# A change to a kernel

A Trainium2 kernel in raw Bass. Each change is traced through the code before it is run; then its result is given, and at the end why.

## The inputs

From the reference program:

~~~python
D_MODEL = 2048
BATCH = 1
SEQ = 256
DEPTH = 1
BLOCK = 128
N_BRANCH = 4
BRANCH_W = D_MODEL // 4
A_HEADS = 4
A_HD = BRANCH_W // (2 * A_HEADS)
B_WIDTH = BRANCH_W
B_BLOCKS = 8
B_CONV = 4
B_C = 8.0
C_HEADS = 4
C_HD = BRANCH_W // C_HEADS
D_HEADS = 8
D_KV = 2
D_GROUP = D_HEADS // D_KV
D_HD = BRANCH_W // D_HEADS
WINDOW = 128
D_FF = -(-8 * D_MODEL // (3 * 256)) * 256
IN_SIZES = (
    2 * A_HEADS * A_HD, 2 * A_HEADS * A_HD, 2 * A_HEADS * A_HD,
    B_WIDTH, B_WIDTH,
    C_HEADS * C_HD, C_HEADS * C_HD, C_HEADS * C_HD, C_HEADS,
    D_HEADS * D_HD, D_KV * D_HD, D_KV * D_HD,
    N_BRANCH * D_MODEL,
)
IN_COLS = sum(IN_SIZES)
RMS_EPS = 1e-6
NEG_INF = -1e30
BLK = 128
EPS = 1e-6
NEG = -1e30
TINY = 1e-30
FORCE = 1e4
A_DILATIONS = (1, 4, 16)
A_WINDOWS = (128, 512, 2048)
A_GROUPS = 3
A_HD_2 = 128
B_HEADS = 16
B_KV = 2
B_REP = B_HEADS // B_KV
B_HD = 64
CMP_LEN = 32
CMP_STRIDE = 16
CMP_HIDDEN = 128
SLC_LEN = 64
N_SEL = 16
WIN = 512
N_BRANCH_2 = 2
def setup_inputs(seed=0):
    out = dict(first_inputs(seed))
    for name, value in second_inputs(seed + 1).items():
        if name != "x":
            out[name + "_2"] = value
    return out
def setup_inputs(seed=0):
    import zlib
    import numpy as np
    out = dict(_drawn_inputs(seed))
    spreads = {}
    factors = {'b_gate': 5.916,
     'diff_lk1': 2.735,
     'diff_lq2': 2.823,
     'diff_subln': 3.683,
     'lru_ba': 8.0,
     'lru_bx': 8.0,
     'swa_sinks': 8.0,
     'norm_ffn': 2.813,
     'norm_mix_2': 6.435,
     'pe_cmp_k_2': 8.0,
     'norm_x_2': 8.0,
     'norm_mem_2': 8.0,
     'norm_ffn_2': 34.68,
     'norm_final_2': 32.313}
    for name, (base, spread) in spreads.items():
        noise = np.random.default_rng([zlib.crc32(name.encode()), seed]).standard_normal(out[name].shape)
        drawn = base * np.exp(spread * noise) if base else spread * noise
        out[name] = jnp.asarray(drawn.astype(out[name].dtype))
    for name, factor in factors.items():
        out[name] = (out[name] * factor).astype(out[name].dtype)
    return out
~~~

## The kernel

This version passes the check below. Parts that the changes do not touch are left out, as marked.

~~~python
from contextlib import ExitStack, contextmanager
from collections import defaultdict
import math
import numpy as np
import concourse.bass as bass
from concourse import mybir
F32 = mybir.dt.float32
BF16 = mybir.dt.bfloat16
F32R = mybir.dt.float32r
I32 = mybir.dt.int32
U32 = mybir.dt.uint32
ALU = mybir.AluOpType
ACT = mybir.ActivationFunctionType
AX = mybir.AxisListType
P = 128
D = 2048
T = 256
KC = D // P
# ... lines 19 to 21 left out
EPS = 1e-6
# ... lines 23 to 81 left out
    for half in range(2):
# ... lines 83 to 88 left out
        self.engine, self.sems, self.found = engine, sems, found
# ... lines 90 to 92 left out
    def at(self, key, more=0):
        v = self.n[key] + more
        per = self.per.get(key, 0)
        return v if self.turn is None or not per else self.turn * per + v
    def up(self, key):
        self.n[key] += 1
        self.last = key
        return self.sems[key], 1
    def next(self, key, unit=1):
        self.n["got " + key] += 1
        v = self.at("got " + key)
        return self.sems[key], v * unit
    def own(self):
        return self.sems[self.last], self.at(self.last)
# ... lines 107 to 128 left out
def hold(eng, sem, value):
    if not isinstance(value, int) or value > 0:
        eng.wait_ge(sem, value)
LOOP_COUNTS = {
# ... lines 133 to 141 left out
    "ACT ffn": {"hi": 8, "got land0": 1, "got land1": 1, "got land2": 1, "got land3": 1, "free_a1": 1, "free_a0": 1, "gate_ready": 2},
# ... lines 143 to 146 left out
    "ACT u1": {"hi": 16, "got land0": 2, "got land1": 2, "got land2": 2, "got land3": 2, "free_a1": 4, "free_a0": 4, "gate_ready": 8, "got gate_free": 8},
# ... lines 148 to 157 left out
def build(nc, dram, out):
# ... lines 159 to 162 left out
    with ctx:
        S = {}
        def sem(*keys):
            for key in keys:
                S[key] = ctx.enter_context(nc.semaphore(key))
        sem("params_in", "x_in0", "x_in1", "x_in2", "x_in3", "mem_in", "gates_in", "small_in", "keys_in", "mem_free", "wk_in", "wv_in", "out_done0", "out_done1", "out_done2", "out_done3", "ones_ready", "table_ready")
        sem(*[f"land{s}" for s in range(RING)])
        sem("hi", "lo", "begun")
        for b in range(8):
            sem(*[f"{what}_{e}{b}" for what in ("full", "free") for e in "av"])
        sem("act", "dve", "pool")
        sem("xh_ready", "xl_ready", "sq_ready", "tmp_ready", "h_ready", "src_ready", "rs_var", "rs_std")
        sem("scored", "exped", "normed", "gate_ready", "gate_free", "conv_ready", "small_hi", "small_lo")
# ... lines 176 to 182 stand in the diff
            skip = (rest - nc.sbuf_base) % period
            if skip:
                sb("skip_" + name, [P, skip // 4])
        ps = ctx.enter_context(nc.psum_tensor("ps", [P, 8, 512], F32))
        hT = sb("hT", [P, KC, T])
# ... lines 188 to 190 left out
        xh, xl = x2[:, :, 0, :], x2[:, :, 1, :]
        raw = sb("raw", [P, RING, D])
# ... lines 193 to 205 left out
        rstd = sb("rstd", [P, T])
# ... lines 207 to 212 left out
        def at(name, kb, shape, dt=F32):
            size = int(np.prod(shape[1:])) * (2 if dt == BF16 else 4)
            assert kb * 1024 + size <= arena_bytes, (name, kb, size, arena_bytes)
            return nc.alloc_sbuf_tensor_at(name, shape, dt, offset=arena0 + int(kb * 1024))
        y2 = at("y2", 0, [P, 16, 2, T], F32R)
        yh, yl = y2[:, :, 0, :], y2[:, :, 1, :]
        tmp = at("tmp", 32, [P, KC, T])
        xc = at("xc", 32, [P, 4, T])
        gg = at("gg", 36, [P, 4, T])
        rr = at("rr", 40, [P, 4, T])
        ii = at("ii", 44, [P, 4, T])
        wab = at("wab", 48, [P, 2, 4, P])
# ... lines 225 to 230 stand in the diff
        ks = at("ks", 51, [P, 3, T])
        vs = at("vs", 54, [P, 6, 2, P])
        nd2 = at("nd2", 60, [P, 3, 2, T])
        triu = at("triu", 66, [P, 2, T])
        gln = at("gln", 68, [P, P])
# ... lines 236 to 277 left out
        e1t = rstd
# ... lines 279 to 287 left out
        keysT = at("keysT", 82, [P, 2, P])
# ... lines 289 to 303 left out
        def p_col(name, j=0, n=1):
            o, w = PARAMS[name]
            return par[:, o + j:o + j + n]
# ... lines 307 to 323 left out
        block = ctx.enter_context(nc.Block())
        @block.sync
        def _(sp):
            k = Counts("SP", S, found)
            sp.dma_start(par[:], dram["params"]).then_inc(S["params_in"], 16)
# ... lines 329 to 336 stand in the diff
                if not isinstance(ordinal, int) or ordinal >= RING:
                    sp.wait_ge(S["hi"], 2 * ordinal - 2 * RING + 2)
                    sp.wait_ge(S["lo"], 2 * ordinal - 2 * RING + 2)
                src = dram[tensor]
                if isinstance(first, tuple):
                    t0, n, c0, c1 = first
                    src = src[t0:t0 + n, :, c0:c1].rearrange("t p w -> p t w")
                    sp.dma_start(raw[:, slot, :].rearrange("p (t w) -> p t w", t=n), src).then_inc(S[f"land{slot}"], 16)
                    return
                idx = first + (step * turn if step else 0)
                src = src[idx] if isinstance(idx, int) else src[bass.ds(idx, 1)].rearrange("o p w -> (o p) w")
                sp.dma_start(raw[:, slot, 0:width], src).then_inc(S[f"land{slot}"], 16)
            for name, turns, chunks in stream:
                n = len(chunks)
# ... lines 351 to 356 stand in the diff
                        for j in range(n):
                            send(chunks[j], i, i * n + (sent + j), (sent + j) % RING)
                sent += turns * n
            for q in range(4):
                sp.wait_ge(S["out_ready"], q + 1)
                sp.dma_start(out[:, 4 * q:4 * q + 4, :], tmp[:, 4 * q:4 * q + 4, :]).then_inc(S[f"out_done{q}"], 16)
            for q in range(4):
                sp.wait_ge(S[f"out_done{q}"], 16)
        @block.tensor
        def _(pe):
            k = Counts("PE", S, found)
            mm = nc.tensor.matmul
            fresh = []
# ... lines 370 to 381 left out
                pe.wait_ge(S["hi"], k.at("begun", 1))
                return k.n["begun"] % 4
            def low():
                pe.wait_ge(S["lo"], k.at("begun"))
            def begin(ins, first):
# ... lines 387 to 394 stand in the diff
                reserve(b)
                o = reg(b)
                for kc0 in range(0, KC, 8):
                    j = high()
                    for kc in range(kc0, kc0 + 8):
                        quarter(kc)
                        c = slice(kc % 8 * P, (kc % 8 + 1) * P)
                        begin(mm(o, wh[:, j, c], x_h[:, kc, :], start=kc == 0, stop=False), kc % 8 == 0)
                        mm(o, wh[:, j, c], x_l[:, kc, :], start=False, stop=False)
                    if spare is not None and kc0 == 8 * spare_at:
                        reserve(spare)
                        wide(j, spare)
                    low()
                    for kc in range(kc0, kc0 + 8):
                        c = slice(kc % 8 * P, (kc % 8 + 1) * P)
                        m = mm(o, wl[:, j, c], x_h[:, kc, :], start=False, stop=kc == KC - 1)
                m.then_inc(*k.up(f"full_{reader}{b}"))
                fresh.clear()
# ... lines 413 to 417 left out
            def parts_T(parts):
                kc = 0
                for b, y0, nk in parts:
                    reserve(b)
                    o = reg(b)
                    for n in range(nk):
                        if kc % 8 == 0:
                            j = unit()
                        c = slice(kc % 8 * P, (kc % 8 + 1) * P)
                        begin(mm(o, wh[:, j, c], yh[:, y0 + n, :], start=n == 0, stop=False), kc % 8 == 0)
                        mm(o, wh[:, j, c], yl[:, y0 + n, :], start=False, stop=False)
                        m = mm(o, wl[:, j, c], yh[:, y0 + n, :], start=False, stop=n == nk - 1)
                        kc += 1
# ... lines 431 to 438 left out
            def rows(first, last):
                x = k.n["got xkl_ready"] % 2
                pe.wait_ge(*k.next("xkl_ready"))
                for t0 in range(0, KC, 8):
                    j = high()
                    for t in range(t0, t0 + 8):
                        o = ps[:, t // 2, (t % 2) * T:(t % 2 + 1) * T]
                        c = slice(t % 8 * P, (t % 8 + 1) * P)
# ... lines 447 to 454 left out
                    for t in range(t0, t0 + 8):
                        o = ps[:, t // 2, (t % 2) * T:(t % 2 + 1) * T]
                        c = slice(t % 8 * P, (t % 8 + 1) * P)
# ... lines 458 to 470 left out
            def sum_squares(b=0, parts=(tmp[:, 0:8], tmp[:, 8:16])):
                reserve(b)
                for q in range(4):
                    pe.wait_ge(*k.next("sq_ready"))
                    for kc in range(4 * q, 4 * q + 4):
                        m = mm(reg(b), ones[:], parts[kc // 8][:, kc % 8, :], start=kc == 0, stop=kc == KC - 1)
                m.then_inc(*k.up(f"full_v{b}"))
            def normed_x():
                fresh.extend([k.next("xl_ready") for q in range(4)])
            def small_mm(b, width, wh_s, wl_s):
                reserve(b)
                pe.wait_ge(*k.next("small_lo"))
                for kc in range(KC):
                    c, o = slice(kc * width, (kc + 1) * width), ps[0:width, b, 0:T]
                    mm(o, wh_s[:, c], xh[:, kc, :], start=kc == 0, stop=False)
                    mm(o, wh_s[:, c], xl[:, kc, :], start=False, stop=False)
                    m = mm(o, wl_s[:, c], xh[:, kc, :], start=False, stop=kc == KC - 1)
# ... lines 488 to 506 left out
                for m in maps:
                    reserve(2 + m)
                    for n, (i, kt) in enumerate(BLOCKS[:n_blocks]):
                        ins = nc.tensor.transpose(ps[:, 2 + m, n * P:(n + 1) * P],
                                                  pr[:, m, i, kt * P:(kt + 1) * P], ident[:])
                    ins.then_inc(*k.up(f"full_a{2 + m}"))
# ... lines 513 to 531 stand in the diff
                turn_V(0, 4)
                tile_T(0)
                fill_gate(4 * h)
                staged(0)
                for m in range(2):
                    qk(2 + m, qs[:, 0], ks[:, 0], 64 * m, 64 * m + 64)
# ... lines 538 to 555 left out
            def less_cum(o):
                for st in range(2):
                    m = mm(o, cumq[:, 16 + st:17 + st].to_broadcast([P, P]), triu[:, st, :],
# ... lines 559 to 806 left out
            pe.wait_ge(S["keys_in"], 16)
# ... lines 808 to 856 left out
        def _(act):
            k = Counts("ACT", S, found)
            f = nc.scalar.activation
            def own():
                act.wait_ge(*k.own())
            def take(b):
                act.wait_ge(S[f"full_a{b}"], k.at(f"free_a{b}", 1))
            def flag(key):
                own()
                f(small[:, 60:61], ones[:, 0:1], ACT.Copy).then_inc(*k.up(key))
            def half(free=False, width=HW):
                u = k.n["hi"]
                ring = u // 2 % RING
                if u % 2 == 0:
                    act.wait_ge(*k.next(f"land{ring}", 16))
                if not free and u >= 4:
                    hold(act, S["begun"], k.at("hi", -2))
                c = u % 2 * HW
                f(wh[:, u % 4, 0:width], raw[:, ring, c:c + width], ACT.Copy).then_inc(*k.up("hi"))
            def split(free=False, width=HW):
                half()
                half(free, width)
            def done(b, meanwhile=None):
                half()
                if meanwhile is not None:
                    meanwhile()
                take(b)
                half(True)
            def gate(n, j, meanwhile=None):
                b = 0 if j % 2 else 1
                done(b, meanwhile)
                f(gt1[:, j % 8, :], reg(b), ACT.Sigmoid, bias=p_col("b_gate", KC * n + j)).then_inc(*k.up(f"free_a{b}"))
# ... lines 889 to 896 left out
            def done_v(b, count):
                half()
                act.wait_ge(S[f"full_v{b}"], count)
                half(True)
            def xsplit(src, n, begun):
                x = k.n["xkh_ready"] % 2
                hold(act, S["begun"], begun)
                f(xkh[:, x, :], dyn(src, n), ACT.Copy).then_inc(*k.up("xkh_ready"))
# ... lines 905 to 928 left out
            def norm(src, arrived=None, parts=True):
                for q in range(4):
                    c = slice(4 * q, 4 * q + 4)
                    if arrived is None:
                        act.wait_ge(*k.next("h_ready"))
                    elif q < len(arrived):
                        act.wait_ge(*arrived[q])
                    f(tmp[:, c, :], src[:, c, :], ACT.Square).then_inc(*k.up("sq_ready"))
                act.wait_ge(*k.next("rs_var"))
                f(rstd[:], rstd[:], ACT.Sqrt).then_inc(*k.up("rs_std"))
                if parts:
                    for q in range(4):
                        c = slice(4 * q, 4 * q + 4)
                        act.wait_ge(*k.next("tmp_ready"))
                        f(xh[:, c, :], tmp[:, c, :], ACT.Copy).then_inc(*k.up("xh_ready"))
            def evac(b, dst, scale=None):
                take(b)
                src = ps[:, b, 0:T]
                if scale is None:
                    f(dst, src, ACT.Copy).then_inc(*k.up(f"free_a{b}"))
                else:
                    f(dst, src, ACT.Copy, scale=scale).then_inc(*k.up(f"free_a{b}"))
# ... lines 951 to 959 left out
                        ins.then_inc(*k.up("exped" if last else "act"))
            def probs_out(maps, n_blocks=3):
                for m in maps:
                    take(2 + m)
                    w = n_blocks * P
# ... lines 965 to 974 stand in the diff
            act.wait_ge(*k.next("lam_b"))
# ... lines 976 to 988 stand in the diff
                f(aa[:, ct, :], rr[:, ct, :], ACT.Exp, scale=small[:, ct:ct + 1]).then_inc(*k.up("act"))
            for ct in range(4):
                f(tt[:, ct, :], rr[:, ct, :], ACT.Tanh, scale=small[:, 8 + ct:9 + ct])\
                    .then_inc(*k.up("lru_exp" if ct == 3 else "act"))
            act.wait_ge(*k.next("lru_m"))
            f(rr[:], rr[:], ACT.Sqrt).then_inc(*k.up("lru_s"))
            def diff_scale():
                act.wait_ge(*k.next("a_ms"))
                f(small[:, 54:56], small[:, 54:56], ACT.Sqrt).then_inc(*k.up("a_sd"))
# ... lines 998 to 1015 left out
            for h in range(4):
                if h == 0:
                    f(f_h[:], p_col("w_cf", 0, 4 * KC), ACT.Copy).then_inc(*k.up("small_hi"))
                done(0)
                evac(0, vt[:])
                if h == 0:
                    take(7)
                    f(narrow[0:4, :], ps[0:4, 7, 0:T], ACT.Copy).then_inc(*k.up("free_a7"))
# ... lines 1024 to 1026 left out
                if h == 0:
# ... lines 1028 to 1030 left out
                    f(small[:, 24:32], small[:, 24:32], ACT.Exp, scale=-1.0).then_inc(*k.up("lsm_b"))
# ... lines 1032 to 1042 left out
            for g in range(2):
                for h in range(2):
                    last = f(ks[64 * h:64 * h + 64, 1 + g, :], ps[64 * g:64 * g + 64, 0, 0:T], ACT.Copy)
# ... lines 1046 to 1048 left out
            def exps_sinks(pair):
                act.wait_ge(*k.next("scored"))
                for m in range(2):
                    for i in range(2):
                        f(small[:, 40 + 2 * m + i:41 + 2 * m + i], p_col("sinks", 2 * pair + m), ACT.Exp,
# ... lines 1054 to 1105 left out
            def spread(b, dst):
# ... lines 1107 to 1117 left out
            f(small_h[:], small_w[:], ACT.Copy).then_inc(*k.up("small_hi"))
# ... lines 1119 to 1131 left out
            def hidden(kv):
                take(5)
                f(hid_c[:, kv, :], ps[:, 5, 0:2 * C_CMP], ACT.Gelu_apprx_tanh).then_inc(*k.up("free_a5"))
                flag("cmp_hid")
            take(7)
            f(narrow[0:48, :], ps[0:48, 7, 0:T], ACT.Copy).then_inc(*k.up("free_a7"))
# ... lines 1138 to 1151 left out
            def nsa_out():
                probs_out([0, 1, 2, 3])
                take(7)
                f(flat(ptc[0:C_CMP, :, :]), ps[0:C_CMP, 7, :], ACT.Copy).then_inc(*k.up("free_a7"))
# ... lines 1156 to 1204 left out
            def squared(q, src, dst):
                f(dst[:, 4 * (q % 2):4 * (q % 2) + 4, :], src[:, 4 * q:4 * q + 4, :], ACT.Square).then_inc(*k.up("sq_ready"))
            def deviation():
                act.wait_ge(*k.next("rs_var"))
                f(rstd[:], rstd[:], ACT.Sqrt).then_inc(*k.up("rs_std"))
            def high_part(q, dst):
                c = slice(4 * q, 4 * q + 4)
                act.wait_ge(*k.next("tmp_ready"))
                f(dst[:, c, :], tmp[:, c, :], ACT.Copy).then_inc(*k.up("xh_ready"))
# ... lines 1214 to 1276 left out
            def keys_out(h):
                take(2)
                f(svs[:, h, :], ps[:, 2, :], ACT.Copy).then_inc(*k.up("free_a2"))
# ... lines 1280 to 1285 left out
            def weigh_hots(n):
                act.wait_ge(*k.next("er_ready"))
                for s in range(4):
                    o = oh_g[:, n % 2, s, :]
                    f(o, o, ACT.Copy, scale=g_t[:, 4 * n + s:4 * n + s + 1]).then_inc(*k.up("act" if s < 3 else "lr_ready"))
            def stage_out(n):
# ... lines 1292 to 1294 left out
                act.wait_ge(S[f"free_v{b}"], marks["route", n])
# ... lines 1296 to 1301 left out
            for c in range(ROUTE_ROW):
                b = c % 2
                done(b)
                f(ag[:, c, :], ps[:, b, 0:T], ACT.Gelu_apprx_tanh).then_inc(*k.up(f"free_a{b}"))
# ... lines 1306 to 1313 left out
            for c in range(ROUTE_ROW, HALF):
# ... lines 1315 to 1318 left out
                f(gt_row[:, b, 0:t], ps[:, b, 0:t], ACT.Gelu_apprx_tanh).then_inc(*k.up("act" if t < T else f"free_a{b}"))
                if t < T:
                    f(ag[:, c, t:T], ps[:, b, t:T], ACT.Gelu_apprx_tanh).then_inc(*k.up(f"free_a{b}"))
# ... lines 1322 to 1332 left out
            def gated_rows(last=False):
                for j in range(8):
# ... lines 1335 to 1339 left out
                    f(gt3[:, b, :], ps[:, b, 0:T], ACT.Gelu_apprx_tanh).then_inc(*k.up(f"free_a{b}"))
# ... lines 1341 to 1347 left out
        def _(dve):
            k = Counts("DVE", S, found)
            v = nc.vector
            def own():
                dve.wait_ge(*k.own())
            def take(b):
                dve.wait_ge(S[f"full_v{b}"], k.at(f"free_v{b}", 1))
            def flag(key):
                own()
                v.memset(small[:, 63:64], 0.0).then_inc(*k.up(key))
            def step(ins):
                ins.then_inc(*k.up("dve"))
                own()
            def half(width=HW):
                u = k.n["lo"]
                ring = u // 2 % RING
                if u % 2 == 0:
                    dve.wait_ge(*k.next(f"land{ring}", 16))
                dve.wait_ge(S["hi"], k.at("lo", 1))
                c = u % 2 * HW
                v.tensor_tensor(wl[:, u % 4, 0:width], raw[:, ring, c:c + width], wh[:, u % 4, 0:width].bitcast(F32),
                                ALU.subtract).then_inc(*k.up("lo"))
            def split(width=HW):
                half()
                half(width)
            def xsplit(src, n):
                x = k.n["xkl_ready"] % 2
                dve.wait_ge(*k.next("xkh_ready"))
                v.tensor_tensor(xkl[:, x, :], dyn(src, n), xkh[:, x, :].bitcast(F32),
                                ALU.subtract).then_inc(*k.up("xkl_ready"))
# ... lines 1378 to 1380 left out
            def residual(src, name, n, more=True, between=None, early=False):
# ... lines 1382 to 1400 left out
                for b in range(8):
                    take(b)
                    h = hT[:, 2 * b:2 * b + 2, :]
                    v.tensor_tensor(h, h, ps[:, b, :].rearrange("p (a t) -> p a t", a=2),
                                    ALU.add).then_inc(*k.up(f"free_v{b}"))
                    if b % 2:
                        flag("h_ready")
            def norm(src, gain, dst=None, each=None):
                take(0)
                v.tensor_scalar(rstd[:], ps[:, 0, 0:T], 1.0 / D, EPS, ALU.mult, ALU.add)\
                    .then_inc(*k.up("free_v0"))
                flag("rs_var")
                dve.wait_ge(*k.next("rs_std"))
                step(v.reciprocal(rstd[:], rstd[:]))
                def lower(q):
                    c = slice(4 * q, 4 * q + 4)
                    dve.wait_ge(*k.next("xh_ready"))
                    v.tensor_tensor(xl[:, c, :], tmp[:, c, :], xh[:, c, :].bitcast(F32),
                                    ALU.subtract).then_inc(*k.up("xl_ready"))
                for q in range(4):
                    for kc in range(4 * q, 4 * q + 4):
                        o = tmp if dst is None else dst
                        v.scalar_tensor_tensor(o[:, kc, :], src[:, kc, :], p_col(gain, kc), rstd[:],
                                               ALU.mult, ALU.mult).then_inc(*k.up("dve"))
                    if dst is None:
                        flag("tmp_ready")
                        if q:
                            lower(q - 1)
                    elif dst is src:
                        flag("h_ready")
                    else:
                        flag(each)
                if dst is None:
                    lower(3)
            def slope(i):
                return p_col("slopes", i) if isinstance(i, int) else p_dyn("slopes", i)
            def score(m, mask, slope_col):
                take(2 + m)
                v.scalar_tensor_tensor(pr[:, m], mask, slope_col, ps[:, 2 + m, :].rearrange("p (i s) -> p i s", i=2),
                                       ALU.mult, ALU.add).then_inc(*k.up(f"free_v{2 + m}"))
# ... lines 1441 to 1444 left out
            def normalise(n, key="normed"):
                rows = pr[:, 0:n].rearrange("p m i s -> p (m i) s")
                v.tensor_tensor(rows, rows, rinv[:, 0:2 * n].unsqueeze(2).to_broadcast([P, 2 * n, T]),
                                ALU.mult).then_inc(*k.up(key))
            def take_y(b, n, lo=0):
                take(b)
                src = ps[:, b, 0:T]
                step(v.tensor_copy(dyn(yh, n), src))
                v.tensor_tensor(dyn(yl, n), src, dyn(yh, n).bitcast(F32), ALU.subtract).then_inc(*k.up(f"free_v{b}"))
# ... lines 1454 to 1460 stand in the diff
            flag("lam_b")
            for j in range(2):
                step(v.tensor_tensor_reduce(gln[:, 0:64], p_col(f"lq{j + 1}", 0, 64), p_col(f"lk{j + 1}", 0, 64),
                                            1.0, 0.0, ALU.mult, ALU.add, small[:, 48 + j:49 + j]))
            flag("lam_b")
            dve.wait_ge(*k.next("lam_a"))
            step(v.tensor_scalar(small[:, 0:4], p_col("lambda", 0, 4), -1.0, 0.0, ALU.mult, ALU.max))
            step(v.tensor_tensor(small[:, 0:4], small[:, 0:4], small[:, 4:8], ALU.add))
            step(v.tensor_scalar(small[:, 8:12], small[:, 0:4], 8.0, None, ALU.mult))
            step(v.tensor_scalar(small[:, 0:4], small[:, 0:4], -8.0, None, ALU.mult))
            flag("lam_b")
            dve.wait_ge(*k.next("lam_a"))
            step(v.tensor_tensor(small[:, 52:53], small[:, 51:52], small[:, 50:51], ALU.subtract))
# ... lines 1474 to 1484 stand in the diff
                                     ALU.mult, ALU.add))
                for j in (2, 1):
                    step(v.scalar_tensor_tensor(xc[:, ct, :], x3[j], p_col("conv_w", 4 * j + ct), xc[:, ct, :],
# ... lines 1488 to 1496 stand in the diff
            v.scalar_tensor_tensor(rr[:], rr[:], 1.0, tt[:], ALU.add, ALU.mult).then_inc(*k.up("lru_m"))
            dve.wait_ge(*k.next("lru_s"))
            step(v.tensor_tensor(ii[:], ii[:], rr[:], ALU.mult))
            for ct in range(4):
                v.tensor_tensor_scan(xc[:, ct, :], aa[:, ct, :], ii[:, ct, :], 0.0, ALU.mult,
                                     ALU.add).then_inc(*k.up("dve"))
            own()
            step(v.tensor_tensor(tt[:], gg[:], xc[:], ALU.mult))
            step(v.tensor_copy(yh[:, 0:4, :], tt[:]))
            step(v.tensor_tensor(yl[:, 0:4, :], tt[:], yh[:, 0:4, :].bitcast(F32), ALU.subtract))
            for ct in range(4):
# ... lines 1508 to 1513 left out
            def mix_in(n, q, meanwhile=None):
# ... lines 1515 to 1522 left out
                for t, b in enumerate(mix_banks(n, q)):
                    j = 4 * q + t
                    o = mix1[:, j, :] if n == 1 else mtmp1[:]
                    take(b)
                    v.tensor_tensor(o, reg(b), gt1[:, j % 8, :], ALU.mult).then_inc(*k.up(f"free_v{b}"))
                    own()
                    if n != 1:
                        step(v.tensor_tensor(mix1[:, j, :], mix1[:, j, :], mtmp1[:], ALU.add))
# ... lines 1531 to 1534 left out
            def diff_end(h):
                take(6)
                v.tensor_copy(ysb[:], ps[:, 6, 0:T].rearrange("p (i e) -> p i e", i=2)).then_inc(*k.up("free_v6"))
                own()
                for i in range(2):
                    step(v.tensor_tensor_reduce(mscr[:], ysb[:, i, :], ysb[:, i, :], 1.0, 0.0, ALU.mult,
                                                ALU.add, small[:, 54 + i:55 + i]))
                v.tensor_scalar(small[:, 54:56], small[:, 54:56], 1.0 / P, EPS, ALU.mult,
                                ALU.add).then_inc(*k.up("a_ms"))
                dve.wait_ge(*k.next("a_sd"))
                step(v.reciprocal(small[:, 56:58], small[:, 54:56]))
# ... lines 1546 to 1552 left out
            def diff_probs():
                dve.wait_ge(*k.next("exped"))
                step(v.reciprocal(rinv[:, 0:4], ssum[:, 0:4]))
# ... lines 1556 to 1558 left out
                v.tensor_tensor(pr[:, 0], pr[:, 0], pr[:, 1], ALU.add).then_inc(*k.up("normed"))
# ... lines 1560 to 1570 left out
            def fox_scores(h):
                take(2)
                for i in range(2):
                    cq = cumq[:, bass.ds(h + 4 * i, 1)]
                    v.scalar_tensor_tensor(pr[:, 0, i, :], ps[:, 2, i * T:(i + 1) * T], cq, nd2[:, 1, i, :],
                                           ALU.add, ALU.add).then_inc(*k.up("free_v2" if i else "dve"))
                bring_max(1)
            def fox_probs():
                dve.wait_ge(*k.next("exped"))
                step(v.reciprocal(rinv[:, 0:2], ssum[:, 0:2]))
                normalise(1)
                own()
            for h in range(4):
                if h == 0:
                    dve.wait_ge(*k.next("small_hi"))
                    v.tensor_tensor(f_l[:], p_col("w_cf", 0, 4 * KC), f_h[:].bitcast(F32),
                                    ALU.subtract).then_inc(*k.up("small_lo"))
# ... lines 1588 to 1590 left out
                if h == 0:
                    take(7)
                    v.tensor_tensor(small[:, 16:24].rearrange("p (i h) -> p i h", i=2),
                                    ps[:, 7, 0:P].rearrange("p (i c) -> p i c", i=2)[:, :, 0:4],
                                    p_col("fox_b_f", 0, 4).unsqueeze(1).to_broadcast([P, 2, 4]),
                                    ALU.add).then_inc(*k.up("free_v7"))
# ... lines 1597 to 1609 left out
                if h == 0:
                    take(7)
                    v.tensor_copy(cumq[:, 0:8], ps[:, 7, 0:8]).then_inc(*k.up("free_v7"))
# ... lines 1613 to 1653 left out
            def unit_turn(i, last=False):
                for n in range(2):
# ... lines 1656 to 1663 left out
                    v.tensor_tensor(dyn(hidT, i * 2 + n), ps[:, 4 + n, 0:T], gt2[:, n, :],
                                    ALU.mult).then_inc(*k.up(f"free_v{4 + n}"))
# ... lines 1666 to 1710 left out
            def blocks_in(kv, pe_name):
                for h in range(2):
                    r = slice(64 * h, 64 * h + 64)
                    src = kcx[r, kv].rearrange("p g (c b) -> p b g c", b=16)
                    for g in range(2):
                        v.tensor_tensor(xw[r, kv, :, g, :], src[:, :, g, h:h + C_CMP],
                                        p_col(pe_name, 16 * h, 16)[r].unsqueeze(2).to_broadcast([64, 16, C_CMP]),
                                        ALU.add).then_inc(*k.up("cmp_in" if h + g == 2 else "dve"))
# ... lines 1719 to 1724 left out
            v.tensor_tensor(small_l[:], small_w[:], small_h[:].bitcast(F32),
                            ALU.subtract).then_inc(*k.up("small_lo"))
# ... lines 1727 to 1737 left out
            v.tensor_copy(kcd[:, :, 0:C_CMP],
                          ps[:, 7, 0:2 * C_CMP].rearrange("p (g c) -> p g c", g=2)).then_inc(*k.up("free_v7"))
            split()
            take(7)
            v.tensor_copy(vcd[0:C_CMP, :, :],
                          ps[0:C_CMP, 7, 0:P].rearrange("p (g c) -> p g c", g=2)).then_inc(*k.up("free_v7"))
# ... lines 1744 to 1753 left out
            def nsa_scores(pair):
                for hh in range(2):
                    take(6 + hh)
                    v.scalar_tensor_tensor(
                        sc[:, hh, :, 0:C_CMP], nd_cmp[:], slope(2 * pair + hh + SLOPE_B),
                        ps[:, 6 + hh, 0:32].rearrange("p (i c) -> p i c", i=2)[:, :, 0:C_CMP],
                        ALU.mult, ALU.add).then_inc(*k.up(f"free_v{6 + hh}"))
# ... lines 1761 to 1787 left out
            def mixed_a(a):
                dve.wait_ge(*k.next("gate_ready"))
                for t in range(4):
                    b, m = 2 + t, mix2[:, 4 * a + t, :]
                    take(b)
                    v.tensor_tensor(m, reg(b), m, ALU.mult).then_inc(*k.up(f"free_v{b}"))
            def mixed_b(u):
                dve.wait_ge(*k.next("gate_ready"))
                for t, b in enumerate(UP_BANKS[u % 2]):
                    j = 2 * u + t
                    take(b)
                    v.tensor_tensor(mtmp[:], reg(b), gate_b(j), ALU.mult).then_inc(*k.up(f"free_v{b}"))
# ... lines 1800 to 1830 left out
            def variance():
                take(7)
                v.tensor_scalar(rstd[:], ps[:, 7, 0:T], 1.0 / D, EPS, ALU.mult, ALU.add).then_inc(*k.up("free_v7"))
                flag("rs_var")
            def inverse():
                dve.wait_ge(*k.next("rs_std"))
# ... lines 1837 to 1842 left out
            def low_part(q, hi, lo):
                c = slice(4 * q, 4 * q + 4)
                dve.wait_ge(*k.next("xh_ready"))
                v.tensor_tensor(lo[:, c, :], tmp[:, c, :], hi[:, c, :].bitcast(F32),
                                ALU.subtract).then_inc(*k.up("xl_ready"))
# ... lines 1848 to 1889 left out
            def cross_scored(pair):
                for m in (2 * pair, 2 * pair + 1):
                    take(2 + m)
                    v.tensor_copy(pr[:, m], ps[:, 2 + m, :].rearrange("p (i s) -> p i s", i=2)).then_inc(*k.up(f"free_v{2 + m}"))
# ... lines 1894 to 1896 left out
            def cross_normed(pair):
# ... lines 1898 to 1901 left out
                v.tensor_tensor(rows, rows, rinv[:, c].unsqueeze(2).to_broadcast([P, 4, T]), ALU.mult).then_inc(*k.up("normed"))
# ... lines 1903 to 1948 left out
            def search(part, h):
# ... lines 1950 to 1964 left out
                elif part == 5:
                    next8(cand2, ctop, cidx, 2)
                    v.tensor_tensor(wts[:, :, h * TOPK:(h + 1) * TOPK], ctop[:],
                                    ctop[:, :, 0:1].to_broadcast([P, 2, TOPK]), ALU.subtract).then_inc(*k.up("dve"))
# ... lines 1969 to 1978 left out
                else:
                    for i in range(2):
                        v.tensor_reduce(etab[:, i, :, h * TOPK:(h + 1) * TOPK], grid(eqb[:])[:, 2 * i:2 * i + 2],
                                        AX.X, ALU.add).then_inc(*k.up("dve"))
# ... lines 1983 to 1990 left out
            def weigh(n, rows):
# ... lines 1992 to 1996 left out
                v.tensor_copy(ag[:, rows:HALF, 4 * n:4 * n + 4], g[:, rows:HALF, :]).then_inc(*k.up(f"free_v{b}"))
# ... lines 1998 to 2005 left out
            for c in range(ROUTE_ROW):
# ... lines 2007 to 2011 left out
                elif c == ROUTE_ROW - 3:
                    dve.wait_ge(*k.next("top_e"))
                    for i in range(2):
                        row = wts[:, i, :].rearrange("p (h s) -> p h s", s=TOPK)
                        total = small[:, 20 + 8 * i:28 + 8 * i]
                        step(v.tensor_reduce(total, row, AX.X, ALU.add))
                        step(v.reciprocal(total, total))
                        step(v.tensor_tensor(row, row, total.unsqueeze(2).to_broadcast([P, 8, TOPK]), ALU.mult))
                    flag("idx_ready")
                elif c == ROUTE_ROW - 1:
                    for n, dst in enumerate((e1t, e2t, g_t)):
                        take(3 + n)
                        v.tensor_copy(dst[:], ps[:, 3 + n, 0:T]).then_inc(*k.up(f"free_v{3 + n}"))
# ... lines 2025 to 2027 left out
            dve.wait_ge(*k.next("a_ready"))
# ... lines 2029 to 2066 left out
            norm(hT, "norm_final_2", tmp, "out_ready")
        @block.gpsimd
        def _(pool):
# ... lines 2070 to 2077 left out
            g.memset(ones[:], 1.0).then_inc(S["ones_ready"], 1)
# ... lines 2079 to 2091 left out
            select(nd2[:, 0], NEG, 0, [[P, 2], [-1, T]], 1)
            select(nd2[:, 0], NEG, 127, [[-P, 2], [1, T]], -1)
            g.memset(nd2[:, 1], 0.0).then_inc(*k.up("pool"))
            select(nd2[:, 1], NEG, 0, [[P, 2], [-1, T]], 1)
            g.memset(triu[:], 1.0).then_inc(*k.up("pool"))
# ... lines 2097 to 2102 stand in the diff
                       allow_small_or_imprecise_dtypes=True).then_inc(*k.up("pool"))
                select(nd2[:, j], NEG, 0, [[P, 2], [-1, T]], 1)
            select(nd2[:, 0], NEG, P, [[-P, 2], [1, T]], -1)
            pool.wait_ge(*k.own())
            g.iota(dist_i[:], [[P, 2], [-1, T]], base=0, channel_multiplier=1).then_inc(S["table_ready"], 1)
            loads = [("dil", 1, small_w[:], dram["w_bgate"], "small_in"), ("dil", 1, w2[:], dram["w_cmp2"], "small_in")]
            loads += [("dil", 1, w1[kv][64 * h:64 * h + 64], dram["w_cmp1"][kv][64 * h:64 * h + 64, 16 * h:16 * h + 16, :],
# ... lines 2110 to 2114 left out
            g.dma_start(memT[:], dram["mem"]).then_inc(S["mem_in"], 16)
# ... lines 2116 to 2130 left out
def layout(x):
# ... lines 2132 to 2134 left out
    arrays = {
# ... lines 2136 to 2138 left out
        "w_branch": np.ascontiguousarray(
            x["w_branch"][0].reshape(BRANCHES, 4, P, KC, P).transpose(3, 2, 0, 1, 4)).reshape(KC, P, D),
        "w_out": x["w_out"][0].reshape(KC, P, D),
        "w_ffn_gate": _tiles(x["w_ffn_gate"][0]),
        "w_ffn_up": _tiles(x["w_ffn_up"][0]),
        "w_ffn_down": x["w_ffn_down"][0].reshape(FT, P, D),
        "w_in_2": _tiles(np.concatenate([w_in2[:, :bg], w_in2[:, bg + 48:]], axis=1)),
        "w_up_2": _tiles(np.concatenate([x["w_up_a_2"][0], x["w_up_b_2"][0]], axis=0)),
        "w_out_2": x["w_out_2"][0].reshape(KC, P, D),
        "w_xq_2": _tiles(x["w_xq_2"][0]),
        "w_xkv_2": _tiles(x["w_xkv_2"][0]),
        "w_xo_2": x["w_xo_2"][0].reshape(4, P, D),
        "w_pq_2": _tiles(x["w_pq_2"][0]),
        "expert_u_2": np.ascontiguousarray(
            x["expert_u_2"][0].reshape(N_KEYS, P, KC, P).transpose(0, 3, 2, 1)).reshape(N_KEYS, P, D),
        "expert_v_2": x["expert_v_2"][0].reshape(N_KEYS, P, D),
        "sub_keys": np.ascontiguousarray(np.stack([x["sub_keys1_2"][0].T, x["sub_keys2_2"][0].T], axis=1)),
# ... lines 2156 to 2161 left out
    arrays["w_ab"] = blocks
# ... lines 2163 to 2175 left out
    parts = {
        "norm_mix": col(x["norm_mix"][0]), "norm_ffn": col(x["norm_ffn"][0]), "norm_final": col(x["norm_final"]),
# ... lines 2178 to 2190 left out
def kernel(**inputs):
# ... lines 2192 to 2195 left out
    dram = {name[3:]: nc.dram_tensor(name, a.shape, F32, kind="ExternalInput").ap() for name, a in arrays.items()}
# ... lines 2197 to 2201 left out
~~~

## The check

Each version is built for the chip and then run in the instruction-level simulator with its race detector on. The run must end, and the outputs must be finite and agree with the reference within bounds. A version can fail by a data race, a semaphore race, a deadlock, NaN or inf, wrong values, a read of memory that it has not written, or a refusal by the build. The simulator fills memory that was never written with NaN and refuses most reads of bytes that still belong to an earlier tile. The race detector takes semaphore waits and drains, with what follows from them, as order. Queue order serves between TensorE's matmuls and transposes, except in the row-tile case below; on another engine it does not order a compute instruction's write after an earlier compute instruction's read, whatever the distance. It also counts as data races, when nothing orders them, two engines on one PSUM bank and 32-partition quadrant, reads included; two matmuls from different row tiles of one tiling mode into one bank and quadrant; and two Pool instructions in which different Q7 cores both read or both write the same 16 partitions, the cores being counted from each operand's start partition. A wait on an engine's compute instruction covers its earlier compute instructions. Most reads of SBUF or PSUM bytes last written under another tensor's name are refused, padding included.

## Change 1, to the kernel above

~~~diff
--- before.py
+++ after.py
@@ -176,7 +176,7 @@
         sem("lru_exp", "lru_m", "lru_s", "lsm_a", "lsm_b", "lsm_c", "cum_ready")
         sem("a_ms", "a_sd", "a_y", "cmp_in", "cmp_hid", "cmp_s", "kv_ready")
         sem("top_m", "top_e", "idx_ready", "lr_ready", "er_ready", "oh_ready", "g1_staged", "g1_out0", "g1_out1", "g1_in0", "g1_in1", "gbuf_free", "w1_free", "lam_a", "lam_b", "early_ready", "masks_free", "out_ready", "y_ready", "xkh_ready", "xkl_ready", "kv2_ready")
-        sem("spread", "a_ready")
+        sem("spread", "a_ready", "gg_in", "rs_done")
         def sb(name, shape, dt=F32):
             return ctx.enter_context(nc.sbuf_tensor(name, shape, dt))
         def place(name, rest, period):
@@ -225,6 +225,7 @@
         aa = at("aa", 52, [P, 4, T])
         tt = at("tt", 56, [P, 4, T])
         xpad = at("xpad", 69, [P, T + 4])
+        nq = [at("nq0", 72, [P, 4, T]), at("nq1", 76, [P, 4, T])]
         pr = at("pr", 32, [P, 4, 2, T])
         pt = at("pt", 40, [P, 4, 512])
         qs = at("qs", 48, [P, 3, T])
@@ -329,8 +330,6 @@
             for q in range(4):
                 c = slice(4 * q, 4 * q + 4)
                 sp.dma_start(hT[:, c, :], dram["x"][:, c, :]).then_inc(S[f"x_in{q}"], 16)
-            sp.dma_start(wab[:], dram["w_ab"]).then_inc(S["gates_in"], 16)
-            sp.dma_start(keysT[:], dram["sub_keys"]).then_inc(S["keys_in"], 16)
             sent = 0
             def send(chunk, turn, ordinal, slot):
                 tensor, first, step, width = chunk
@@ -351,6 +350,9 @@
                 if turns == 1:
                     for j in range(n):
                         send(chunks[j], 0, sent + j, (sent + j) % RING)
+                        if sent + j == 1:
+                            sp.dma_start(wab[:], dram["w_ab"]).then_inc(S["gates_in"], 16)
+                            sp.dma_start(keysT[:], dram["sub_keys"]).then_inc(S["keys_in"], 16)
                 else:
                     assert n % RING == 0 and sent >= RING
                     with sp.Fori(0, turns) as i:
@@ -387,8 +389,9 @@
                 if first:
                     ins.then_inc(*k.up("begun"))
             def quarter(kc):
-                if fresh and kc % 4 == 0:
-                    pe.wait_ge(*fresh[kc // 4])
+                step = KC // len(fresh) if fresh else KC
+                if fresh and kc % step == 0:
+                    pe.wait_ge(*fresh[kc // step])
             def wide(j, b):
                 mm(ps[:, b, 0:384], wh[:, j, 0:P], x2[:, 15].rearrange("p s t -> p (s t)")[:, 0:384], start=True, stop=True)
             def tile_T(b, reader="a", x_h=xh, x_l=xl, spare=None, spare_at=1):
@@ -513,19 +516,28 @@
             def pv_T(o, v, m, first, last):
                 mm(o, v(0), pt[:, m, 0:T], start=first, stop=False, skip_group_check=True)
                 return mm(o[:, P:T], v(1), pt[:, m, T:T + P], start=False, stop=last, skip_group_check=True)
-            pe.wait_ge(S["ones_ready"], 1)
-            sum_squares()
-            normed_x()
-            for ct in range(4):
-                tile_T(0, "v")
-                tile_T(1)
+            def lru_tiles(ct):
+                for n in range(2):
+                    tile_T(4 * (ct % 2) + n, "v", yh, yl)
+            def lru_gates(ct):
                 pe.wait_ge(*k.next("conv_ready"))
-                if ct == 0:
-                    pe.wait_ge(S["gates_in"], 16)
                 for gate in range(2):
                     reserve(2 + gate)
                     mm(ps[:, 2 + gate, 0:T], wab[:, gate, ct, :], xc[:, ct, :], start=True,
                        stop=True).then_inc(*k.up(f"full_a{2 + gate}"))
+            fresh.extend([k.next("xl_ready") for n in range(8)])
+            lru_tiles(0)
+            pe.wait_ge(S["ones_ready"], 1)
+            sum_squares(7)
+            lru_tiles(1)
+            pe.wait_ge(S["gates_in"], 16)
+            lru_gates(0)
+            lru_tiles(2)
+            lru_gates(1)
+            lru_tiles(3)
+            lru_gates(2)
+            lru_gates(3)
+            normed_x()
             for h in range(4):
                 tile_T(0)
                 tile_T(1)
@@ -965,10 +977,16 @@
                     f(pt[:, m, 0:w], ps[:, 2 + m, 0:w], ACT.Copy).then_inc(*k.up(f"free_a{2 + m}"))
             act.wait_ge(S["params_in"], 16)
             act.wait_ge(S["ones_ready"], 1)
-            norm(hT, [(S[f"x_in{q}"], 16) for q in range(4)])
+            for q in range(4):
+                act.wait_ge(S[f"x_in{q}"], 16)
+                for kc in range(4 * q, 4 * q + 4):
+                    f(yh[:, kc, :], hT[:, kc, :], ACT.Copy, scale=p_col("norm_mix", kc)).then_inc(*k.up("xh_ready" if kc % 2 else "act"))
+            split()
+            split()
+            for q in range(4):
+                c = slice(4 * q, 4 * q + 4)
+                f(tmp[:, c, :], hT[:, c, :], ACT.Square).then_inc(*k.up("sq_ready"))
             act.wait_ge(S["table_ready"], 1)
-            split()
-            split()
             f(small[:, 4:8], p_col("lambda", 0, 4), ACT.Abs).then_inc(*k.up("act"))
             own()
             f(small[:, 4:8], small[:, 4:8], ACT.Exp, scale=-1.0).then_inc(*k.up("lam_a"))
@@ -976,13 +994,25 @@
             f(small[:, 4:8], small[:, 4:8], ACT.Ln).then_inc(*k.up("lam_a"))
             act.wait_ge(*k.next("lam_b"))
             f(small[:, 50:52], small[:, 48:50], ACT.Exp).then_inc(*k.up("lam_a"))
-            for ct in range(4):
-                split()
-                done(1)
-                f(gg[:, ct, :], ps[:, 1, 0:T], ACT.Gelu_apprx_tanh).then_inc(*k.up("free_a1"))
+            def lru_gate(ct):
+                act.wait_ge(*k.next("gg_in"))
+                f(gg[:, ct, :], gg[:, ct, :], ACT.Gelu_apprx_tanh).then_inc(*k.up("act"))
                 for b, dst, bias in ((2, rr, "ba"), (3, ii, "bx")):
                     take(b)
                     f(dst[:, ct, :], ps[:, b, 0:T], ACT.Sigmoid, bias=p_col(bias, ct)).then_inc(*k.up(f"free_a{b}"))
+            for ct in range(4):
+                split()
+                done_v(4 * (ct % 2) + 1, ct // 2 + 1)
+                if ct == 0:
+                    act.wait_ge(*k.next("rs_var"))
+                    f(rstd[:], rstd[:], ACT.Sqrt).then_inc(*k.up("rs_std"))
+                else:
+                    lru_gate(ct - 1)
+                if ct in (1, 2):
+                    for q in (2 * ct - 2, 2 * ct - 1):
+                        act.wait_ge(*k.next("tmp_ready"))
+                        f(xh[:, 4 * q:4 * q + 4, :], nq[q % 2][:], ACT.Copy).then_inc(*k.up("xh_ready"))
+            lru_gate(3)
             act.wait_ge(*k.next("lam_b"))
             own()
             for ct in range(4):
@@ -1454,7 +1484,12 @@
                 flag("y_ready")
             dve.wait_ge(S["params_in"], 16)
             dve.wait_ge(S["table_ready"], 1)
-            norm(hT, "norm_mix")
+            for kc in range(KC):
+                if kc % 2 == 0:
+                    dve.wait_ge(*k.next("xh_ready"))
+                v.scalar_tensor_tensor(yl[:, kc, :], hT[:, kc, :], p_col("norm_mix", kc), yh[:, kc, :].bitcast(F32),
+                                       ALU.mult, ALU.subtract).then_inc(*k.up("xl_ready" if kc % 2 else "dve"))
+            split()
             split()
             dve.wait_ge(*k.next("lam_a"))
             step(v.tensor_scalar(small[:, 4:8], small[:, 4:8], 1.0, None, ALU.add))
@@ -1474,11 +1509,10 @@
             step(v.tensor_scalar(small[:, 52:53], small[:, 52:53], -LAM_INIT, None, ALU.add))
             step(v.tensor_scalar(gln[:], p_col("subln", 0, P), 1.0 - LAM_INIT, None, ALU.mult))
             step(v.memset(xpad[:], 0.0))
-            split()
-            for ct in range(4):
-                half()
-                take(0)
-                v.tensor_copy(xpad[:, 3:3 + T], ps[:, 0, 0:T]).then_inc(*k.up("free_v0"))
+            def conv(ct):
+                b = 4 * (ct % 2)
+                take(b)
+                v.tensor_tensor(xpad[:, 3:3 + T], ps[:, b, 0:T], rstd[:], ALU.mult).then_inc(*k.up(f"free_v{b}"))
                 own()
                 x3 = [xpad[:, j:j + T] for j in range(4)]
                 step(v.tensor_scalar(xc[:, ct, :], x3[3], p_col("conv_w", 12 + ct), p_col("conv_b", ct),
@@ -1488,9 +1522,31 @@
                                                 ALU.mult, ALU.add))
                 v.scalar_tensor_tensor(xc[:, ct, :], x3[0], p_col("conv_w", ct), xc[:, ct, :],
                                        ALU.mult, ALU.add).then_inc(*k.up("conv_ready"))
-                own()
-                half()
+            def gate_row(ct):
+                b = 4 * (ct % 2) + 1
+                take(b)
+                v.tensor_tensor(gg[:, ct, :], ps[:, b, 0:T], rstd[:], ALU.mult).then_inc(*k.up(f"free_v{b}"))
+                flag("gg_in")
+            split()
+            split()
+            take(7)
+            v.tensor_scalar(rstd[:], ps[:, 7, 0:T], 1.0 / D, EPS, ALU.mult, ALU.add).then_inc(*k.up("free_v7"))
+            flag("rs_var")
+            dve.wait_ge(*k.next("rs_std"))
+            step(v.reciprocal(rstd[:], rstd[:]))
+            flag("rs_done")
+            conv(0)
+            gate_row(0)
+            for ct in range(1, 4):
                 split()
+                conv(ct)
+                split()
+                gate_row(ct)
+                if ct < 3:
+                    for q in (2 * ct - 2, 2 * ct - 1):
+                        dve.wait_ge(*k.next("xh_ready"))
+                        v.tensor_tensor(xl[:, 4 * q:4 * q + 4, :], nq[q % 2][:], xh[:, 4 * q:4 * q + 4, :].bitcast(F32),
+                                        ALU.subtract).then_inc(*k.up("xl_ready"))
             dve.wait_ge(*k.next("lru_exp"))
             step(v.tensor_tensor(ii[:], ii[:], xc[:], ALU.mult))
             step(v.tensor_tensor(rr[:], aa[:], aa[:], ALU.mult))
@@ -2097,6 +2153,13 @@
             select(triu[:], 0.0, 0, [[-P, 2], [1, T]], -1)
             pool.wait_ge(*k.own())
             g.memset(rstd[:, 0:1], 0.0).then_inc(S["table_ready"], 1)
+            pool.wait_ge(S["rs_done"], 1)
+            for q in range(4):
+                if q >= 2:
+                    pool.wait_ge(S["xl_ready"], 7 + q)
+                for kc in range(4 * q, 4 * q + 4):
+                    g.scalar_tensor_tensor(nq[q % 2][:, kc % 4, :], hT[:, kc, :], p_col("norm_mix", kc), rstd[:],
+                                           ALU.mult, ALU.mult).then_inc(*k.up("pool" if kc % 4 < 3 else "tmp_ready"))
             pool.wait_ge(S["masks_free"], 1)
             for j in range(3):
                 g.iota(nd2[:, j], dist, base=0, channel_multiplier=-1,
~~~

### Trace

1. Hunks in order.
   - New semaphores gg_in and rs_done.
   - nq0 and nq1 at 72 and 76 KiB, 4 KiB each.
   - SP issues the wab and keysT DMAs after chunk ordinal 1.
   - quarter takes its step from len(fresh).
   - PE replaces the first norm and LRU loop. Tiles read yh/yl into banks 0/1 and 4/5 with reader v; sum_squares uses bank 7; the gates use banks 2/3.
   - ACT writes yh, then the squares, and evacuates later in lru_gate.
   - DVE writes yl, scales by rstd in conv and gate_row, and makes xl.
   - Pool makes the normed x in nq and raises tmp_ready.

2. SP. `if sent + j == 1` sits in the turns == 1 branch. Looped streams assert `sent >= RING`, so the first stream is unlooped and ordinal 1 is met once. PE waits gates_in 16 before lru_gates(0) and keys_in later. Both DMAs are still issued, so those waits can be met.

3. xh_ready and xl_ready. ACT raises xh_ready at odd kc: 8 times. DVE waits at even kc for values 1..8; at kc=0 value 1 means yh[1] is written, and yh[0] is earlier on ACT, so covered. DVE raises xl_ready 8 times. PE holds 8 entries in fresh, step = 16//8 = 2: kc=0 waits 1, kc=2 waits 2, kc=14 waits 8. Each covers yl[kc+1]. fresh.clear() ends this after the first tile. normed_x then takes 9..12 with step 4. Totals are 12 each for ACT increments, DVE waits and increments, and PE waits.

4. Weight halves. ACT still makes 4 before the loop and 16 in it. DVE makes 4 early, 4 before take(7), and 4 for each of ct=1..3, so 20 as before. Is the unguarded `half(True)` safe? At ct=0, u=4,5,6 wait begun 2,3,4; full_v1>=1 then means tile 1 (units 2,3) is complete, and u=7 overwrites slot 3, last unit 3. At ct=1, full_v5>=1 ends units 6,7 and u=11 replaces 7. At ct=3, full_v5>=2 ends 14,15 and u=19 replaces 15. The counts 1,1,2,2 agree with `ct // 2 + 1`.

5. Deadlock at the start. DVE needs hi up to 8 before take(7). ACT u=7 needs tile 1, which needs lo 4 and xl_ready 8, both issued before. sum_squares(7) needs the squares, which ACT issues after its first two splits and before any wait for DVE's lambda work. DVE then raises rs_var, ACT takes it after done_v(1,1), and DVE gets rs_std. No cycle here.

6. Middle trip, ct=1. PE tiles 2 and 3 use lo 5..8, already made. ACT u=8..11 need begun 6..8 and full_v5. lru_gates(0) needs conv(0). lru_tiles(2) reuses bank 0 after conv(0)'s free_v0 and bank 1 after gate_row(0). The body of reserve is left out; it is called for every bank, and the printed increments supply both. DVE makes lo 9,10, conv(1) on bank 4, lo 11,12, gate_row(1) on bank 5. ACT's lru_gate(0) needs gg_in 1 and banks 2,3, all supplied.

7. Last trip, ct=3. u=16,17 need begun 14,15, hence lo 14,15; these are from DVE's ct=2 trip, whose conv(2) needs full_v0>=2, and that tile needs only lo 10. DVE's ct=2 wait for xh_ready 11,12 needs ACT after lru_gate(1), which needs gg_in 2 and lru_gates(1) after lru_tiles(2). All of that precedes. The final lru_gate(3) needs gate_row(3), whose splits need hi 20, already issued by then. No hang.

8. Pool ring. q=0,1 start after rs_done. q=2 overwrites nq0 and waits xl_ready 9: eight early increments plus the q=0 one, and that DVE instruction followed ACT's xh_ready 9, so both readers are done. q=3 waits 10. ACT at ct=1 waits tmp_ready 1,2 and at ct=2 waits 3,4, by which time xl_ready 10 has been issued in DVE's ct=1. Params and hT reach Pool through rs_done, since DVE had waited params_in and ACT had waited every x_in.

9. tmp_ready has two producers now. Pool gives 1..4; DVE's next increments follow xh_ready 12, so the increments are ordered. DVE's own count runs 4 low, so own() straight after flag("tmp_ready") would pass early. Does a printed caller depend on it? In norm, the next flag comes after `dve` increments, and own() waits on those, covering the earlier memset of small[:,63]. After q=3 the lower calls raise xl_ready. Printed uses hold; lines 1837 to 1842 are left out.

10. Aliases. tmp spans 32 to 48 KiB; xc, gg, rr and ii lie on it. PE is the only reader of the squares, and DVE writes xc and gg after take(7), the last matmul. ACT's rr and ii follow full_a2/3, after conv. yh[:,0:4] is rewritten after take(5) of the last tile, so PE has finished. The owners of 72 to 80 KiB in lines 236 to 277 are left out.

11. Removed own() after conv_ready. conv(1) rewrites xpad, which conv(0)'s last instruction reads. Between them gate_row(0) increments free_v1 and `flag("gg_in")` waits on it, a later DVE instruction, so the read is covered. The same holds for the later trips. gg's in-place gelu follows gg_in, and DVE reads gg after lru_exp and lru_s, later ACT increments.

12. rstd. Pool's memset precedes table_ready, and DVE waits it before writing. ACT's Sqrt is between rs_var and rs_std; the reciprocal is stepped before rs_done. The next DVE rewrite follows xh_ready 12, hence Pool's last read.

13. Values. The projection is linear, and rstd depends on the token alone, along the free axis of ps, so scaling the result by rstd[:] equals normalising first. The bias is added after. yh plus yl recover gain times x, with the same three-product split. Tile order n=0 conv, n=1 gate keeps the chunk order.

14. Legality. Pool's scalar_tensor_tensor touches only SBUF, with a [P,1] scalar, on all 128 partitions, so each core keeps its own 16. The GPSIMD page of the Trainium skill forbids only PSUM there and does not say whether this form is offered. The ACT copy with a per-partition scale is used in weigh_hots too. DVE reads one PSUM operand each time.

15. Weighing. No fault is found in the printed lines. The riskiest new access is Pool's rewrite of nq0 at q=2, closed by `pool.wait_ge(S["xl_ready"], 7 + q)`. Remaining doubt lies in the Pool opcode, the unseen tenants of 72 to 80 KiB, and the unseen tmp_ready callers. The forecast is a pass.

Verdict before the run: it passes the check (chance of passing: 77 in 100).

### Result

The version was refused by the build.

~~~text
ValueError: I-33506: Engine Pool is invalid for TensorScalarPtr instruction. Must be DVE. A scalar_tensor_tensor runs only on the Vector engine (DVE), and the compiler refuses the program. Use nc.vector.scalar_tensor_tensor
  line 2261, in kernel: wrong = build(nc, dram, out)
  line 2124, in build: @block.gpsimd
  line 2161, in _: g.scalar_tensor_tensor(nq[q % 2][:, kc % 4, :], hT[:, kc, :], p_col("norm_mix", kc), rstd[:],
~~~

## Trying a fix

The build stops at line 2161, the `g.scalar_tensor_tensor` that change 1 adds to the Pool block to fill `nq`. Lines 2124 and 2261 are only its enclosing block and the call to `build`. The form lowers to TensorScalarPtr, which the message allows on DVE alone, so Pool cannot multiply by `p_col("norm_mix", kc)` and by `rstd[:]` in one instruction. No other Pool use is printed. A repair that keeps this work on Pool, with one `tmp_ready` per quarter, has to avoid the scalar_tensor_tensor. Two `tensor_tensor` multiplies do that, the gain entering as a broadcast tensor. The second multiply reads what the first wrote, so Pool waits between them.

~~~diff
--- before.py
+++ after.py
@@ -2158,7 +2158,10 @@
                 if q >= 2:
                     pool.wait_ge(S["xl_ready"], 7 + q)
-                for kc in range(4 * q, 4 * q + 4):
-                    g.scalar_tensor_tensor(nq[q % 2][:, kc % 4, :], hT[:, kc, :], p_col("norm_mix", kc), rstd[:],
-                                           ALU.mult, ALU.mult).then_inc(*k.up("pool" if kc % 4 < 3 else "tmp_ready"))
+                g.tensor_tensor(nq[q % 2][:], hT[:, 4 * q:4 * q + 4, :],
+                                p_col("norm_mix", 4 * q, 4).unsqueeze(2).to_broadcast([P, 4, T]),
+                                ALU.mult).then_inc(*k.up("pool"))
+                pool.wait_ge(*k.own())
+                g.tensor_tensor(nq[q % 2][:], nq[q % 2][:], rstd[:].unsqueeze(1).to_broadcast([P, 4, T]),
+                                ALU.mult).then_inc(*k.up("tmp_ready"))
             pool.wait_ge(S["masks_free"], 1)
             for j in range(3):
~~~

Both Pool instructions are now plain tensor multiplies in SBUF over all 128 partitions, in the same multiplication order as before. `tmp_ready` still reaches 4, and the wait on `pool` orders the in-place step. The ring waits at q=2 and q=3 still cover both readers. The `pool` total falls by 8, which printed waits follow through `k.own()`. The remaining risk lies in left-out absolute counts and tenants of 72 to 80 KiB, which the build refusal may have hidden. Chance of passing: 72 in 100.

The patched version failed with a data race.

~~~text
RaceCondition: Single-core race (core 0)
WRITE(small) without proper synchronization with prior op WRITE(small) which is DVE instruction #1619, but this WRITE is only synchronized with DVE instructions through #1618.
Prior Instruction I-30854 : DVE Memset wait:S[dve]>=376 out=[dt.float32@small_set+63:[[64, 128], [1, 1]]] mode=Const constant=0  update:S[tmp_ready]++1
Current Instruction I-30856 : DVE Memset wait:S[tmp_ready]>=11 out=[dt.float32@small_set+63:[[64, 128], [1, 1]]] mode=Const constant=0  update:S[src_ready]++1
~~~

### A second try, on top of the first

The build refusal is gone, so the first cause and patch stand, and a fault hidden behind it now shows. Step 9 of the trace named the slip but held that printed uses escaped it. The prior instruction, I-30854, is the memset of `small[:, 63:64]` in `flag("tmp_ready")`. The current one, I-30856, is the memset of a flag for `src_ready`, whose `own()` waits `tmp_ready` >= 11. DVE counts 11 increments of its own, but Pool has added 4, so the prior memset brings 15 and its seventh already gave 11. That caller is likely in a left-out line. `own()` needs a semaphore that only its engine raises. Giving the Pool hand-over its own one, `nq_ready`, cures every such caller at once, and DVE and ACT again count `tmp_ready` alike.

~~~diff
--- before.py
+++ after.py
@@ -177,5 +177,5 @@
         sem("a_ms", "a_sd", "a_y", "cmp_in", "cmp_hid", "cmp_s", "kv_ready")
         sem("top_m", "top_e", "idx_ready", "lr_ready", "er_ready", "oh_ready", "g1_staged", "g1_out0", "g1_out1", "g1_in0", "g1_in1", "gbuf_free", "w1_free", "lam_a", "lam_b", "early_ready", "masks_free", "out_ready", "y_ready", "xkh_ready", "xkl_ready", "kv2_ready")
-        sem("spread", "a_ready", "gg_in", "rs_done")
+        sem("spread", "a_ready", "gg_in", "rs_done", "nq_ready")
         def sb(name, shape, dt=F32):
             return ctx.enter_context(nc.sbuf_tensor(name, shape, dt))
@@ -1011,5 +1011,5 @@
                 if ct in (1, 2):
                     for q in (2 * ct - 2, 2 * ct - 1):
-                        act.wait_ge(*k.next("tmp_ready"))
+                        act.wait_ge(*k.next("nq_ready"))
                         f(xh[:, 4 * q:4 * q + 4, :], nq[q % 2][:], ACT.Copy).then_inc(*k.up("xh_ready"))
             lru_gate(3)
@@ -2163,5 +2163,5 @@
                 pool.wait_ge(*k.own())
                 g.tensor_tensor(nq[q % 2][:], nq[q % 2][:], rstd[:].unsqueeze(1).to_broadcast([P, 4, T]),
-                                ALU.mult).then_inc(*k.up("tmp_ready"))
+                                ALU.mult).then_inc(*k.up("nq_ready"))
             pool.wait_ge(S["masks_free"], 1)
             for j in range(3):
~~~

Pool raises `nq_ready` four times and ACT waits for 1 to 4. `tmp_ready` is left to DVE, so `own()` after its eleventh flag waits for that very memset, and ACT's later waits start from 1 as DVE's increments do. One more semaphore is the only space taken. The remaining risk is a left-out wait with a fixed `tmp_ready` count, or a later race that the report stopped before, since it names only the first. Chance of passing: 82 in 100.

The patched version passed the check.

The run confirms both repairs together under the check; the patched version was not run on a chip. The patch cures both faults and keeps the change. It gives up the single Pool instruction per row for two multiplies per quarter, with a wait between them, and spends one semaphore. The caller that raises `src_ready` is in left-out lines, so its place is a guess. No other printed place needs the same mending.

## Why change 1 failed

The first rule comes from the build's message: a scalar_tensor_tensor is accepted on the Vector engine only. Before the change the normalised x was made by `norm` on `v`, so Pool never held the form.

The second rule is that `own()` waits for its engine's own count of the key it raised last, which is right only while every increment from another engine is ordered after that wait or after the increments that it counts. A foreign increment ordered after neither can let the wait pass one increment too soon. The second try's sentence that `own()` needs a semaphore that only its engine raises is therefore stricter than the rule, though such a semaphore is enough. Here the surplus came from Pool's four quarters, whose increments all came before DVE's, and `flag` calls `own()` before its memset of `small[:, 63:64]`, so two flags in a row could write that column with no order between them. Queue order on DVE does not serve the race detector there. Before the change DVE alone raised `tmp_ready`, and its count and the semaphore agreed.

On a chip. The build refuses this version, so no program exists and nothing reaches a chip.

The trace in hindsight. Step 14 went wrong. It took memory space, partitions and scalar shape for the whole legality check of the Pool call. Step 15 named the Pool opcode as a doubt yet still forecast a pass. What was assumed is that an elementwise form found on DVE also exists on Pool. In the printed code every other scalar_tensor_tensor is called through `v`, which is `nc.vector`, while the printed Pool lines outside the change use memset, iota, select and DMA starts. The new call had no precedent on its engine, though the code alone does not prove a refusal.

Step 9 found the second fault's mechanism, that DVE's count runs 4 low and `own()` would pass early. It then rested on printed callers, and the second run showed a caller that it had not seen. A slip of that kind is better removed at its source than weighed by the callers in view.

The recounts hold: xh_ready and xl_ready reach 12 each, and lo reaches 20. Step 7 is off by one. Begun 14 and 15 imply lo 13 and 14, because `low()` waits only for the units already begun. Both come from DVE's ct=2 trip, so its conclusion stands.

To carry over. When a change moves an elementwise operation to Pool, check that Pool offers that very instruction as well as that its operands are in SBUF; a scalar_tensor_tensor is accepted on the Vector engine only. When the move hands a semaphore to a second producer, check every wait that an engine makes on its own count of it, or give the new producer its own semaphore.
